# A change to a kernel

A Trainium2 kernel in raw Bass. Each change is traced through the code before it is run; then its result is given, and at the end why.

## The inputs

From the reference program:

~~~python
D_MODEL = 2048
BATCH = 1
SEQ = 512
DEPTH = 1
DEC_BATCH = 1
DEC_SEQ = 64
PAST_LEN = 128
CHUNK = 64
N_META = 16
HEAD_DIM = 64
MIX_WIDTH = D_MODEL
FOX_WIDTH = MIX_WIDTH // 2
SWA_WIDTH = MIX_WIDTH - FOX_WIDTH
N_FOX_HEADS = FOX_WIDTH // HEAD_DIM
N_SWA_HEADS = SWA_WIDTH // HEAD_DIM
N_SWA_KV = N_SWA_HEADS // 4
SWA_GROUP = N_SWA_HEADS // N_SWA_KV
SWA_KV_WIDTH = N_SWA_KV * HEAD_DIM
WINDOW = 128
WINDOW_CHUNKS = WINDOW // CHUNK
N_BUCKETS = 32
MAX_DISTANCE = 128
Q_BLOCK = 128
ALPHA = (2 * DEPTH) ** 0.25
BETA = (8 * DEPTH) ** -0.25
LN_EPS = 1e-5
NEG = -1e30
SCALE = HEAD_DIM ** -0.5
SPLIT_SIZES = (FOX_WIDTH, FOX_WIDTH, FOX_WIDTH, FOX_WIDTH, N_FOX_HEADS,
               SWA_WIDTH, SWA_KV_WIDTH, SWA_KV_WIDTH, SWA_WIDTH)
IN_COLS = sum(SPLIT_SIZES)
kernel_name = "hybrid_fox_swa_streaming_step"
_drawn_inputs = setup_inputs
def setup_inputs(seed: int = 0) -> dict:
    key = jax.random.key(seed)
    ks = jax.random.split(key, 16)
    swa_len = min(WINDOW, PAST_LEN)
    f32 = jnp.float32
    return {
        "x_prompt": jax.random.normal(ks[0], (BATCH, SEQ, D_MODEL), f32),
        "x_sample": jax.random.normal(ks[1], (DEC_BATCH, DEC_SEQ, D_MODEL), f32),
        "cache_fox_k": jax.random.normal(ks[2], (DEPTH, DEC_BATCH, PAST_LEN, N_FOX_HEADS, HEAD_DIM), f32),
        "cache_fox_v": jax.random.normal(ks[3], (DEPTH, DEC_BATCH, PAST_LEN, N_FOX_HEADS, HEAD_DIM), f32),
        "cache_fox_logf": jax.nn.log_sigmoid(2.0 + jax.random.normal(ks[4], (DEPTH, DEC_BATCH, PAST_LEN, N_FOX_HEADS), f32)),
        "cache_swa_k": jax.random.normal(ks[5], (DEPTH, DEC_BATCH, swa_len, N_SWA_KV, HEAD_DIM), f32),
        "cache_swa_v": jax.random.normal(ks[6], (DEPTH, DEC_BATCH, swa_len, N_SWA_KV, HEAD_DIM), f32),
        "meta_tokens": jax.random.normal(ks[7], (N_META, D_MODEL), f32),
        "w_in": jax.random.normal(ks[8], (DEPTH, D_MODEL, IN_COLS), f32) * D_MODEL ** -0.5,
        "b_forget": 2.0 + 0.5 * jax.random.normal(ks[9], (DEPTH, N_FOX_HEADS), f32),
        "swa_sinks": 0.5 * jax.random.normal(ks[10], (DEPTH, N_SWA_HEADS), f32),
        "rel_bias": 0.1 * jax.random.normal(ks[11], (N_BUCKETS, N_SWA_HEADS), f32),
        "w_out": jax.random.normal(ks[12], (DEPTH, MIX_WIDTH, D_MODEL), f32) * (MIX_WIDTH ** -0.5 * BETA),
        "ln_g": 1.0 + 0.05 * jax.random.normal(ks[13], (DEPTH, D_MODEL), f32),
        "ln_b": 0.02 * jax.random.normal(ks[14], (DEPTH, D_MODEL), f32),
    }
def setup_inputs(seed=0):
    import zlib
    import numpy as np
    out = dict(_drawn_inputs(seed))
    spreads = {}
    factors = {'cache_fox_k': 4.382,
     'cache_fox_v': 3.027,
     'cache_fox_logf': 8.0,
     'swa_sinks': 52.661,
     'rel_bias': 24.237,
     'ln_b': 2.793}
    for name, (base, spread) in spreads.items():
        noise = np.random.default_rng([zlib.crc32(name.encode()), seed]).standard_normal(out[name].shape)
        drawn = base * np.exp(spread * noise) if base else spread * noise
        out[name] = __import__('jax').numpy.asarray(drawn.astype(out[name].dtype))
    for name, factor in factors.items():
        out[name] = (out[name] * factor).astype(out[name].dtype)
    return out
~~~

## The kernel

This version passes the check below. Parts that the changes do not touch are left out, as marked.

~~~python
from contextlib import ExitStack
import numpy as np
import concourse.bass as bass
from concourse import mybir
F32 = mybir.dt.float32
F32R = mybir.dt.float32r
ALU = mybir.AluOpType
ACT = mybir.ActivationFunctionType
AX = mybir.AxisListType.X
P = 128
D_MODEL = 2048
SEQ, DEC_SEQ, PAST, N_META = 512, 64, 128, 16
HD, CHUNK = 64, 64
N_HEADS = 16
WINDOW = 128
N_BUCKETS, MAX_DISTANCE = 32, 128
SCALE = HD ** -0.5
ALPHA = 2.0 ** 0.25
LN_EPS = 1e-5
NEG = -1e30
KO = D_MODEL // P
TOK = N_META + SEQ + DEC_SEQ
NQ = SEQ + DEC_SEQ
# ... lines 24 to 26 left out
FOX_PAIRS = SWA_PAIRS = N_HEADS // 2
PAIRS = FOX_PAIRS + SWA_PAIRS
KV_SETS = FOX_PAIRS + 2
PROJ_TILES = 4 * FOX_PAIRS + 2 * 2 + 2 * SWA_PAIRS
NT = D_MODEL // 512
OUT_TILES = 4 * NT
W_TILES = PROJ_TILES + OUT_TILES
W_LEN = KO * P
X_PARTS = 8
# ... lines 36 to 41 stand in the diff
def t5_bucket(rel):
    half, exact = N_BUCKETS // 2, N_BUCKETS // 4
    n = abs(rel)
# ... lines 45 to 57 left out
    def base(g):
        return 12 * g
# ... lines 60 to 77 left out
    def base(g):
        return 10 * g + 2 * FOX_PAIRS
# ... lines 80 to 95 left out
class Stretch:
    def __init__(self, tiles, n0, own=None, pair=None, kv=None, kind=None, g=None, kvs=None,
                 turn_before=None, keep=False, first=False, final=False):
# ... lines 99 to 116 stand in the diff
        self.end = max(self.steps, (self.out_at or 0) + 1)
    def at(self, plan, s):
        return [u for u in range(10) if self.kind and plan[u] == s]
    def bank(self, k, h):
        return h
    def score_bank(self, p):
        return 5 if self.final else 2 + p % 2
    def turn_bank(self, p):
# ... lines 125 to 130 stand in the diff
    with ctx:
        place = [(nc.sbuf_base + 63) // 64 * 64]
        def sb(name, shape, dt, at=None):
            size = int(np.prod(shape[1:])) * 4
            if at is None:
                at = place[0]
                place[0] += (size + 31) // 32 * 32
            return nc.alloc_sbuf_tensor_at(name, shape, dt, offset=at)
        def sem(name):
# ... lines 140 to 145 stand in the diff
        stage_at = place[0]
        x_raw = sb("x_raw", [P, KO, TOK], F32)
        mixT = sb("mixT", [P, KO, TOK], F32, at=stage_at)
        rows = sb("rows", [P, MT, D_MODEL], F32, at=stage_at)
        attention_at = place[0] = stage_at + MT * D_MODEL * 4
# ... lines 151 to 159 left out
        bias = sb("bias", [P, 2, 2 * P], F32)
        o_nat = sb("o_nat", [P, 5, P], F32)
        g_tmp = sb("g_tmp", [P, 2, NQ // 2], F32)
        cq = sb("cq", [P, 5, N_HEADS], F32)
        ident = sb("ident", [P, P], F32)
# ... lines 165 to 172 left out
        wff = o_nat[:, 0:2, :].rearrange("p a b -> p (a b)")
        bias_rows, relT, lfc = pt[0:16, 0, 0:3, :], pt[0:16, 1, 0, 0:32], pt[0:16, 1, 1, :]
        bias_rows = bias_rows.rearrange("p a b -> p (a b)")
# ... lines 176 to 187 stand in the diff
        rel_rows = nc.dram_tensor("rel_rows", [N_HEADS, REL], F32, kind="Internal").ap()
        rel_copies = nc.dram_tensor("rel_copies", [N_HEADS, P, REL], F32, kind="Internal").ap()
        x_loaded = [sem(f"x_loaded{i}") for i in range(X_PARTS)]
        small_loaded = sem("small_loaded")
        w_loaded = [sem("w_loaded0"), sem("w_loaded1")]
        x_high, x_low = sem("x_high"), sem("x_low")
        w_high, w_low = sem("w_high"), sem("w_low")
        projected = [sem("projected0"), sem("projected1")]
        evacuated = [sem("evacuated0"), sem("evacuated1")]
        gates_summed, gate_step, gate_exp = sem("gates_summed"), sem("gate_step"), sem("gate_exp")
        c_ready, c_stored, cq_turned, cq_ready = (sem(n) for n in ("c_ready", "c_stored", "cq_turned", "cq_ready"))
# ... lines 199 to 201 left out
        row_terms_loaded = sem("row_terms_loaded")
        k_cached, v_cached = sem("k_cached"), sem("v_cached")
        k_stored, v_stored, kept_stored = sem("k_stored"), sem("v_stored"), sem("kept_stored")
        pair_terms = sem("pair_terms")
        silu_tanh = sem("silu_tanh")
        scored, score_read, masked, max_ready = sem("scored"), sem("score_read"), sem("masked"), sem("max_ready")
        max_raw, exp_done, sink_done, total_done, recip_done = (
            sem(n) for n in ("max_raw", "exp_done", "sink_done", "total_done", "recip_done"))
        turned, turned_read = sem("turned"), sem("turned_read")
        valued, value_read = sem("valued"), sem("value_read")
        heads_turned, gated = sem("heads_turned"), sem("gated")
# ... lines 213 to 221 stand in the diff
            run(Stretch("vgqk", 0, own=Fox, pair=0, kv=0, first=True))
            with engine.Fori(1, FOX_PAIRS) as g:
                run(Stretch("vgqk", 4 * g, own=Fox, pair=g, kv=g, kind=Fox, g=g - 1, kvs=g))
            for m in range(2):
                first, n0 = FOX_PAIRS + 4 * m, 4 * FOX_PAIRS + 10 * m
                run(Stretch("vgqk", n0, own=Swa, pair=first, kv=FOX_PAIRS + m, kind=Swa if m else Fox,
                            g=first - 1, kvs=FOX_PAIRS + m, turn_before=first - 2 if m else None, keep=True))
# ... lines 229 to 239 stand in the diff
            step = KO // X_PARTS
            for i in range(X_PARTS):
                sp.dma_start(x_raw[:, i * step:(i + 1) * step, :],
                             xT[:, i * step:(i + 1) * step, :]).then_inc(x_loaded[i], 16)
                if i == 3:
                    sp.dma_start(w_raw[0][:], w_all[0]).then_inc(w_loaded[0], 16)
            sp.dma_start(w_raw[1][:], w_all[1]).then_inc(w_loaded[1], 16)
            with sp.Fori(1, W_TILES // 2) as j:
                for i in range(2):
                    sp.wait_ge(w_high, 4 * j + 2 * i - 2)
# ... lines 250 to 267 stand in the diff
                             (sink[:], sinks.partition_broadcast(P))):
                pool.dma_start(dst, src).then_inc(small_loaded, 16)
            pool.dma_start(kept_k, keep_k).then_inc(kept_stored, 16)
            pool.dma_start(kept_v, keep_v).then_inc(kept_stored, 16)
            nc.gpsimd.memset(ident[:], 0.0).then_inc(constants, 1)
            nc.gpsimd.memset(causal[:], 0.0).then_inc(constants, 1)
            pool.wait_ge(constants, 2)
            nc.gpsimd.memset(bias[0:CHUNK, :, 3 * CHUNK:], NEG).then_inc(constants, 1)
            pool.wait_ge(constants, 3)
            nc.gpsimd.memset(bias[CHUNK:P, :, 0:CHUNK], NEG).then_inc(constants, 1)
# ... lines 278 to 295 left out
            def run(st):
                g, kv = st.pair, st.kv
                before = st.kind is not None
                if st.own is Swa and st.kind is Fox:
                    pool.dma_start(rel_copies, rel_rows.rearrange("h (o n) -> h o n", o=1)
                                   .broadcast_to([N_HEADS, P, REL])).then_inc(bias_copied, 16)
                    pool.wait_ge(bias_copied, 16)
                if kv is not None:
                    for h in range(2):
                        pool.wait_ge(evacuated[h], st.n0 + 1)
                    row = (kv if st.own is Fox else kv - FOX_PAIRS) * P
                    out = fvT if st.own is Fox else svT
                    pool.sem_inc(pool_passed, 1)
                    pool.dma_start(out[bass.ds(row, P), :], vT[:]).then_inc(v_stored, 16)
                if st.own is Fox:
                    pool.wait_ge(c_stored, 16)
                    if before:
                        pool.wait_ge(score_read, Fox.base(g))
                    pool.sem_inc(pool_passed, 1)
                    for head in range(2):
                        pool.dma_start(cbc[:, head, :], c_rows[bass.ds(2 * g + head, 1), :]
                                       .rearrange("a n -> (a n)").partition_broadcast(P)
                                       ).then_inc(row_terms_loaded, 16)
                if st.own is Swa:
                    pool.wait_ge(score_read, Swa.base(g))
                    pool.sem_inc(pool_passed, 1)
                    load_bias(g)
                if kv is not None:
                    if before:
                        pool.wait_ge(scored, st.kind.base(st.g) + st.kind.PIECES)
                    pool.sem_inc(pool_passed, 1)
                    pool.dma_start(kc[:], k_cache[bass.ds(kv, 1)].rearrange("a p n -> p (a n)")
                                   ).then_inc(k_cached, 16)
                    if before:
                        pool.wait_ge(valued, 10 * st.g + 10)
                    pool.sem_inc(pool_passed, 1)
                    pool.dma_start(v_nat[:, V_CACHE, :], v_cache[bass.ds(kv, 1)].rearrange("a p n -> p (a n)")
                                   ).then_inc(v_cached, 16)
                    for h in range(2):
                        pool.wait_ge(evacuated[h], st.n0 + len(st.tiles))
                    out = fkT if st.own is Fox else skT
# ... lines 337 to 364 stand in the diff
                act.wait_ge(projected[h], n + 1)
                first, width = span(tile, h)
                src = ps[:, st.bank(k, h), 0:width]
                if tile == "g":
                    nc.scalar.activation(g_tmp[:, h, :], src, ACT.Tanh, scale=0.5).then_inc(silu_tanh, 1)
                elif tile == "q":
                    nc.scalar.activation(qT[:, first - N_META:first - N_META + width], src, ACT.Copy,
                                         scale=SCALE).then_inc(evacuated[h], 1)
                else:
                    dst, stored = (kT, k_stored) if tile == "k" else (vT, v_stored)
# ... lines 375 to 390 left out
            def keep_turned(st, u):
# ... lines 392 to 396 left out
                for i, piece in enumerate(st.kind.blocks(tile)):
# ... lines 398 to 401 left out
                    while j < len(piece):
# ... lines 403 to 406 left out
                        src = ps[0:w, bank, j * P:k * P].rearrange("p (b q) -> p b q", q=P)[:, :, 0:q]
                        ins = nc.scalar.activation(pt[0:w, u % 2, b + j:b + k, 0:q], src, ACT.Copy)
                        j = k
                    ins.then_inc(turned_read, 1)
                    b += len(piece)
            def normalize(st, u):
                index, head = UNITS[u]
                slot, n = u % 5, 10 * st.g + u + 1
                q = P if QTILE[index] < 4 else DEC_SEQ
                act.wait_ge(valued, n)
# ... lines 417 to 423 stand in the diff
                        evacuate(st, k, 0)
                    if r == 0 and 1 <= k <= len(st.tiles):
                        evacuate(st, k - 1, 1)
                    if k < len(st.tiles) and r in (1, 4):
                        n = st.n0 + k
                        weights_high(n + 1, (k + 1) % 2, r // 4,
                                     None if st.first and k == 0 else (projected[1], n))
                    for u in st.at(st.score_at, s - 1):
                        probabilities(st, u)
                    for u in st.at(st.turn_at, s - 1):
# ... lines 434 to 439 stand in the diff
                nc.scalar.activation(xh[:, part, :], x_raw[:, part, :], ACT.Copy).then_inc(x_high, 1)
            for half in range(2):
                weights_high(0, 0, half)
            act.wait_ge(gate_step, 2)
            nc.scalar.activation(e, az, ACT.Exp, scale=-1.0).then_inc(gate_exp, 1)
# ... lines 445 to 472 stand in the diff
                nc.vector.scalar_tensor_tensor(out=at_pair(st.pair, h * (NQ // 2), NQ // 2), in0=g_tmp[:, h, :],
                                               scalar=1.0, in1=ps[:, st.bank(k, h), 0:NQ // 2], op0=ALU.add,
                                               op1=ALU.mult).then_inc(evacuated[h], 1)
            def at_pair(g, first, width):
                return mixT[:, bass.ds(g, 1), first:first + width].rearrange("p a n -> p (a n)")
            def pair_constants(st):
                if st.kind is Fox:
                    nc.vector.tensor_copy(cqp[:, 0:4, :], cq[:, 0:4, bass.ds(2 * st.g, 2)]).then_inc(pair_terms, 1)
                    nc.vector.tensor_copy(cqp[0:DEC_SEQ, 4, :], cq[0:DEC_SEQ, 4, bass.ds(2 * st.g, 2)]
                                          ).then_inc(pair_terms, 1)
                else:
                    src = sink[:, bass.ds(2 * st.g - 2 * FOX_PAIRS, 2)]
# ... lines 485 to 524 left out
            def reciprocals(st, u):
                slot, n = u % 5, 10 * st.g + u + 1
# ... lines 527 to 530 left out
                dve.wait_ge(exp_done, n)
                if st.kind is Swa:
                    dve.wait_ge(sink_done, n - 10 * FOX_PAIRS)
# ... lines 534 to 544 stand in the diff
                                                           (P, 4, 1, 1, 0), (DEC_SEQ, 5, 1, 1, 1))):
                    dve.wait_ge(v_turned, 2 * st.kv + bank + 1)
# ... lines 547 to 553 stand in the diff
                    k, r = divmod(s, STEPS)
                    if r == 4 and k < len(st.tiles) and st.tiles[k] == "g":
                        silu(st, k, 0)
                    if r == 0 and 1 <= k <= len(st.tiles) and st.tiles[k - 1] == "g":
                        silu(st, k - 1, 1)
                    if k < len(st.tiles) and r in (1, 4):
                        weights_low(st.n0 + k + 1, (k + 1) % 2, r // 4)
                    for u in st.at(st.score_at, s):
                        scores(st, u)
# ... lines 563 to 573 stand in the diff
            ins.then_inc(bias_made, 1)
            nc.vector.memset(ones, 1.0).then_inc(ones_made, 1)
            for i in range(X_PARTS):
                part = slice(i * KO // X_PARTS, (i + 1) * KO // X_PARTS)
                dve.wait_ge(x_high, i + 1)
                nc.vector.tensor_tensor(xl[:, part, :], x_raw[:, part, :], xh[:, part, :].bitcast(F32),
                                        ALU.subtract).then_inc(x_low, 1)
# ... lines 581 to 583 left out
            for h in range(2):
                half = slice(h * (TOK // 2), (h + 1) * (TOK // 2))
# ... lines 586 to 606 left out
            for i, (out, src, start) in enumerate((
# ... lines 608 to 612 left out
                nc.vector.tensor_tensor_scan(out, ones[:, 0:n], src, start, ALU.mult, ALU.add).then_inc(c_ready, 1)
            dve.wait_ge(cq_turned, 1)
            nc.vector.tensor_copy(cq[:, 0:4, :], ps[:, O_BANK, 0:64].rearrange("p (a b) -> p a b", b=16)
                                  ).then_inc(cq_ready, 1)
# ... lines 617 to 660 stand in the diff
                n, slot = st.n0 + k, k % 2
                first, width = span(st.tiles[k], h)
                if quarter == 0 and not (st.first and k == 0):
                    pe.wait_ge(evacuated[h], n)
                if h == 0 and quarter % 2 == 0:
                    pe.wait_ge(w_low, 2 * n + quarter // 2 + 1)
                for ko in range(4 * quarter, 4 * quarter + 4):
                    if st.first and k == 0 and h == 0 and ko % 2 == 0:
                        pe.wait_ge(x_low, ko // 2 + 1)
                    w = slice(ko * P, (ko + 1) * P)
                    for i, (a, b) in enumerate(((wh, xh), (wh, xl), (wl, xh))):
                        ins = nc.tensor.matmul(ps[:, st.bank(k, h), 0:width], a[slot][:, w], b[:, ko, first:first + width],
# ... lines 673 to 722 left out
            def values(st, u):
# ... lines 724 to 732 left out
                pe.wait_ge(turned_read, st.kind.base(st.g) + st.kind.first(u) + pieces)
                for j, (_, w, block_) in enumerate(blocks):
                    ins = nc.tensor.matmul(ps[0:q, st.value_bank(u), 0:HD], pt[0:w, u % 2, j, 0:q],
                                           v_nat[0:w, block_, HD * head:HD * head + HD],
                                           start=(j == 0), stop=(j == len(blocks) - 1))
                ins.then_inc(valued, 1)
            def turn_heads(st, g):
                pe.wait_ge(value_read, 10 * g + 10)
                if g is st.turn_before:
# ... lines 742 to 750 stand in the diff
                    pe.wait_ge(evacuated[h], st.n0 + 1)
                if st.kind:
                    pe.wait_ge(gated, 2 * st.g + (0 if st.keep else 2))
                for bank, blocks in enumerate((((0, N_META), (N_META, P), (N_META + P, P), (N_META + 2 * P, P)),
                                               ((N_META + 3 * P, P), (NEW, DEC_SEQ)))):
                    for j, (first, w) in enumerate(blocks):
# ... lines 757 to 762 stand in the diff
                    for u in st.at(st.value_at, s):
                        values(st, u)
                    for u in st.at(st.turn_at, s):
                        turn(st, u)
                    for u in st.at(st.score_at, s):
                        score(st, u)
                    if st.turn_before is not None and s == st.before_at:
                        turn_heads(st, st.turn_before)
                    if s == st.out_at:
                        turn_heads(st, st.g)
                    if s == st.v_at:
# ... lines 774 to 779 stand in the diff
                    pe.wait_ge(x_loaded[ko * X_PARTS // KO], 16)
                for h in range(2):
                    ins = nc.tensor.matmul(ps[0:16, O_BANK + h, 0:TOK // 2], wff[:, ko * 16:(ko + 1) * 16],
                                           x_raw[:, ko, h * (TOK // 2):(h + 1) * (TOK // 2)],
                                           start=(ko == 0), stop=(ko == KO - 1))
            ins.then_inc(gates_summed, 1)
            pe.wait_ge(c_ready, 3)
            pe.wait_ge(constants, 6)
            for index in range(5):
                tile = QTILE[index]
                first, q = (N_META + P * tile, P) if tile < 4 else (NEW + PAST, DEC_SEQ)
                ins = nc.tensor.transpose(ps[0:q, O_BANK, 16 * index:16 * index + 16], cT[:, first:first + q],
# ... lines 792 to 825 stand in the diff
    swa = [8 * m + group * e + p for m in range(2) for p in range(4) for e in range(2)]
    return fox, swa
def kernel(x_prompt, x_sample, cache_fox_k, cache_fox_v, cache_fox_logf, cache_swa_k, cache_swa_v,
# ... lines 829 to 832 left out
    width = N_HEADS * HD
# ... lines 834 to 885 left out
    ins, args = {}, {}
    for name, a in arrays.items():
        ins[f"in_{name}"] = np.ascontiguousarray(a)
        args[name] = nc.dram_tensor(f"in_{name}", a.shape, F32, kind="ExternalInput").ap()
    for name, shape in outputs.items():
        args[name] = nc.dram_tensor(f"out_{name}", shape, F32, kind="ExternalOutput").ap()
# ... lines 892 to 908 left out
~~~

## The check

Each version is built for the chip and then run in the instruction-level simulator with its race detector on. The run must end, and the outputs must be finite and agree with the reference within bounds. A version can fail by a data race, a semaphore race, a deadlock, NaN or inf, wrong values, a read of memory that it has not written, or a refusal by the build. The simulator fills memory that was never written with NaN and refuses most reads of bytes that still belong to an earlier tile.

## Change 1, to the kernel above

~~~diff
--- before.py
+++ after.py
@@ -36,6 +36,9 @@
 MT = 5
 REL = 384
 STEPS = 8
+GROUPS = 4
+OUT_STEPS = KO * MT // GROUPS
+TILE_STEPS = OUT_STEPS // 4
 UNITS = [(index, head) for index in range(5) for head in range(2)]
 QTILE = [3, 2, 1, 0, 4]
 V_NEW, V_CACHE = 5, 6
@@ -99,18 +102,17 @@
         self.tiles, self.n0, self.own, self.pair, self.kv = tiles, n0, own, pair, kv
         self.kind, self.g, self.kvs = kind, g, kvs
         self.turn_before, self.keep, self.first, self.final = turn_before, keep, first, final
-        self.steps = STEPS * len(tiles)
+        self.steps = OUT_STEPS if final else STEPS * len(tiles)
         self.depth = 1 if final else 2
-        if self.steps >= 32:
+        if final:
+            score, turn, value = [[u + c for u in range(10)] for c in (1, 3, 5)]
+        elif self.steps >= 32:
             score, turn, value = [[2 * u + c for u in range(10)] for c in (1, 4, 7)]
-        elif final:
-            score, turn, value = [[u + c for u in range(10)] for c in (1, 3, 5)]
         else:
-            last = self.steps - 1 if tiles else 17
-            score, turn, value = [[min(u + c, last) for u in range(10)] for c in (1, 4, 7)]
+            score, turn, value = [[min(u + c, self.steps - 1) for u in range(10)] for c in (1, 4, 7)]
         self.score_at, self.turn_at, self.value_at = score, turn, value
         self.out_at = None if kind is None or keep else value[-1] + 2
-        self.before_at = 1 if final else 2
+        self.before_at = 0 if final else 2
         self.v_at = None
         if "v" in tiles:
             self.v_at = value[-1] + 3 if kind else 20
@@ -125,6 +127,8 @@
         return 6 if self.final else 4 + p % 2
     def value_bank(self, u):
         return 7 if self.final else 6 + u % 2
+    def heads_bank(self, part):
+        return (6 if self.final else 4) + part
 def build(nc, xT, w_all, w_ff, b_f, lf_cache, k_cache, v_cache, sinks, rel, keep_k, keep_v,
           x_p, x_s, ln_g, ln_b, y_p, y_s, fkT, fvT, lf_out, skT, svT, kept_k, kept_v):
     ctx = ExitStack()
@@ -140,6 +144,7 @@
             return ctx.enter_context(nc.semaphore(name))
         xh = sb("xh", [P, KO, TOK], F32R)
         xl = sb("xl", [P, KO, TOK], F32R)
+        w_raw_at = place[0]
         w_raw = [sb(f"w_raw{i}", [P, W_LEN], F32) for i in range(2)]
         wh = [sb(f"wh{i}", [P, W_LEN], F32R) for i in range(2)]
         wl = [sb(f"wl{i}", [P, W_LEN], F32R) for i in range(2)]
@@ -176,12 +181,15 @@
         z, e, u1, wk, az = (tb[0:16, i, :] for i in range(5))
         ones = cbc[0:16, 0, 0:TOK]
         lfT = kT[0:16, :]
-        gain = sb("gain", [P, D_MODEL], F32, at=attention_at)
-        shift = sb("shift", [P, D_MODEL], F32, at=attention_at + 8192)
-        stats = sb("stats", [P, MT, NT, 6], F32, at=attention_at + 16384)
-        moments = sb("moments", [P, MT, 2], F32, at=attention_at + 17408)
-        rstd = sb("rstd", [P, 3, MT], F32, at=attention_at + 17536)
-        eps = sb("eps", [P, 1], F32, at=attention_at + 17664)
+        more_at, norm_at = attention_at, attention_at + 4 * 4 * W_LEN
+        wh += [sb(f"wh{2 + i}", [P, W_LEN], F32R, at=more_at + 2 * i * 4 * W_LEN) for i in range(2)]
+        wl += [sb(f"wl{2 + i}", [P, W_LEN], F32R, at=more_at + (2 * i + 1) * 4 * W_LEN) for i in range(2)]
+        stats = sb("stats", [P, MT, NT, 6], F32, at=norm_at)
+        moments = sb("moments", [P, MT, 2], F32, at=norm_at + 512)
+        rstd = sb("rstd", [P, 2, MT], F32, at=norm_at + 576)
+        eps = sb("eps", [P, 1], F32, at=norm_at + 640)
+        gain = sb("gain", [P, D_MODEL], F32, at=w_raw_at)
+        shift = sb("shift", [P, D_MODEL], F32, at=w_raw_at + 4 * W_LEN)
         ps = ctx.enter_context(nc.psum_tensor("ps", [P, 8, 512], F32))
         T_BANK, O_BANK = 4, 6
         c_rows = nc.dram_tensor("c_rows", [N_HEADS, C_LEN], F32, kind="Internal").ap()
@@ -213,9 +221,10 @@
         v_turned, v_ready = sem("v_turned"), sem("v_ready")
         mix_high, mix_low = sem("mix_high"), sem("mix_low")
         rows_loaded, norm_loaded = sem("rows_loaded"), sem("norm_loaded")
+        out_tile_done = sem("out_tile_done")
         out_summed, residual, stat_done = sem("out_summed"), sem("residual"), sem("stat_done")
-        norm_step, norm_root, norm_scaled, norm_gained, norm_done = (
-            sem(n) for n in ("norm_step", "norm_root", "norm_scaled", "norm_gained", "norm_done"))
+        moments_ready, root_ready, rstd_ready, eps_ready, centred, normed = (
+            sem(n) for n in ("moments_ready", "root_ready", "rstd_ready", "eps_ready", "centred", "normed"))
         y_stored = sem("y_stored")
         pool_passed, pe_passed = sem("pool_passed"), sem("pe_passed")
         def whole(engine, run):
@@ -229,11 +238,24 @@
                 with engine.Fori(first + 1, first + 4) as g:
                     run(Stretch("gq", 2 * g + (n0 + 2 - 2 * first), own=Swa, pair=g, kind=Swa, g=g - 1,
                                 kvs=FOX_PAIRS + m + 1, turn_before=g - 2, keep=True))
-            run(Stretch("", PROJ_TILES, kind=Swa, g=PAIRS - 1, kvs=KV_SETS, turn_before=PAIRS - 2))
+            run(Stretch("", PROJ_TILES, kind=Swa, g=PAIRS - 1, kvs=KV_SETS, turn_before=PAIRS - 2, final=True))
         def span(kind_of_tile, h):
             if kind_of_tile in "kv":
                 return h * (TOK // 2), TOK // 2
             return N_META + h * (NQ // 2), NQ // 2
+        def out_split(weights, s):
+            t, r = divmod(s, TILE_STEPS)
+            if r in (1, 3):
+                weights(PROJ_TILES + t + 1, (t + 1) % 2, r // 2, out_free(t + 1) if t else None)
+        def out_free(t, back=2):
+            return out_tile_done, t - back + 1
+        def mixed_at(s):
+            last = PAIRS - 1
+            return [k for k in range(1, PAIRS) if s == (k - 1 if k < last else 16)]
+        def last_bank(m):
+            return (MT + m) % 8
+        def row_range(m):
+            return slice(0, P) if m < 4 else slice(P - DEC_SEQ, P)
         block = ctx.enter_context(nc.Block())
         @block.sync
         def _(sp):
@@ -250,18 +272,17 @@
                     sp.wait_ge(w_low, 4 * j + 2 * i - 2)
                     sp.dma_start(w_raw[i][:], w_all[bass.ds(2 * j + i, 1)].rearrange("a p n -> p (a n)")
                                  ).then_inc(w_loaded[i], 16)
-            sp.wait_ge(gated, 2 * PAIRS)
-            sp.wait_ge(v_stored, 16 * KV_SETS)
-            sp.wait_ge(k_stored, 16 * KV_SETS)
-            sp.dma_start(gain[:], ln_g.partition_broadcast(P)).then_inc(norm_loaded, 16)
-            sp.dma_start(shift[:], ln_b.partition_broadcast(P)).then_inc(norm_loaded, 16)
+            for i, (dst, src) in enumerate(((gain, ln_g), (shift, ln_b))):
+                sp.wait_ge(w_high, 2 * (W_TILES - 1 + i))
+                sp.wait_ge(w_low, 2 * (W_TILES - 1 + i))
+                sp.dma_start(dst[:], src.partition_broadcast(P)).then_inc(norm_loaded, 16)
             for m in range(MT):
-                sp.wait_ge(norm_done, m + 1)
-                if m < 4:
-                    sp.dma_start(y_p[m * P:(m + 1) * P, :], rows[:, m, :]).then_inc(y_stored, 16)
-                else:
-                    sp.dma_start(y_s, rows[P - DEC_SEQ:P, m, :]).then_inc(y_stored, 16)
-            sp.wait_ge(y_stored, 16 * MT)
+                for half in range(2):
+                    c = slice(half * (D_MODEL // 2), (half + 1) * (D_MODEL // 2))
+                    sp.wait_ge(normed, 2 * m + half + 1)
+                    out = y_p[m * P:(m + 1) * P, c] if m < 4 else y_s[:, c]
+                    sp.dma_start(out, rows[row_range(m), m, c]).then_inc(y_stored, 16)
+            sp.wait_ge(y_stored, 2 * 16 * MT)
         @block.gpsimd
         def _(pool):
             for dst, src in ((wff, w_ff), (bf[:], b_f), (lfc, lf_cache), (relT, rel),
@@ -337,28 +358,25 @@
                     pool.sem_inc(pool_passed, 1)
                     pool.dma_start(out[bass.ds(row, P), :], kT[:]).then_inc(k_stored, 16)
             whole(pool, run)
-            pool.wait_ge(mix_high, KO)
-            pool.wait_ge(mix_low, KO)
-            for m in range(4):
-                pool.dma_start(rows[:, m, :], x_p[m * P:(m + 1) * P, :]).then_inc(rows_loaded, 16)
-            pool.dma_start(rows[P - DEC_SEQ:P, 4, :], x_s).then_inc(rows_loaded, 16)
             for m in range(MT):
-                r = slice(0, P) if m < 4 else slice(P - DEC_SEQ, P)
-                pool.wait_ge(norm_gained, m + 1)
-                if m:
-                    pool.wait_ge(norm_done, m)
-                nc.gpsimd.tensor_tensor(rows[r, m, :], rows[r, m, :], shift[r, :], ALU.add).then_inc(norm_done, 1)
+                if m in (0, 4):
+                    last = -(-min(m + 4, MT) * D_MODEL // TOK) if m == 0 else KO
+                    pool.wait_ge(mix_high, last)
+                    pool.wait_ge(mix_low, last)
+                src = x_p[m * P:(m + 1) * P, :] if m < 4 else x_s
+                pool.dma_start(rows[row_range(m), m, :], src).then_inc(rows_loaded, 16)
             for s, n in ((v_stored, KV_SETS), (k_stored, KV_SETS), (kept_stored, 2), (lf_stored, 1)):
                 pool.wait_ge(s, 16 * n)
         @block.scalar
         def _(act):
             def weights_high(n, slot, half, free=None):
+                raw = slot % 2
                 if half == 0:
-                    act.wait_ge(w_loaded[slot], 8 * (n - slot) + 16)
+                    act.wait_ge(w_loaded[raw], 8 * (n - raw) + 16)
                     if free is not None:
                         act.wait_ge(*free)
                 a = half * (W_LEN // 2)
-                nc.scalar.activation(wh[slot][:, a:a + W_LEN // 2], w_raw[slot][:, a:a + W_LEN // 2],
+                nc.scalar.activation(wh[slot][:, a:a + W_LEN // 2], w_raw[raw][:, a:a + W_LEN // 2],
                                      ACT.Copy).then_inc(w_high, 1)
             def evacuate(st, k, h):
                 tile, n = st.tiles[k], st.n0 + k
@@ -417,7 +435,12 @@
                 act.wait_ge(recip_done, n)
                 nc.scalar.activation(o_nat[0:q, index, HD * head:HD * head + HD], ps[0:q, st.value_bank(u), 0:HD],
                                      ACT.Copy, scale=recip[0:q, slot:slot + 1]).then_inc(value_read, 1)
+            def mixed_high(ko):
+                act.wait_ge(gated, 2 * ko + 2)
+                nc.scalar.activation(xh[:, ko, 0:NQ], mixT[:, ko, 0:NQ], ACT.Copy).then_inc(mix_high, 1)
             def run(st):
+                if st.final:
+                    mixed_high(0)
                 for s in range(st.end + 1):
                     k, r = divmod(s, STEPS)
                     if r == 4 and k < len(st.tiles):
@@ -434,6 +457,10 @@
                         keep_turned(st, u)
                     for u in st.at(st.value_at, s - 1):
                         normalize(st, u)
+                    if st.final:
+                        out_split(weights_high, s)
+                        for ko in mixed_at(s):
+                            mixed_high(ko)
             for i in range(X_PARTS):
                 part = slice(i * KO // X_PARTS, (i + 1) * KO // X_PARTS)
                 act.wait_ge(x_loaded[i], 16)
@@ -445,28 +472,27 @@
             act.wait_ge(gate_step, 3)
             nc.scalar.activation(az, u1, ACT.Ln).then_inc(gate_exp, 1)
             whole(act, run)
-            for ko in range(KO):
-                act.wait_ge(gated, 2 * ko + 2)
-                nc.scalar.activation(xh[:, ko, 0:NQ], mixT[:, ko, 0:NQ], ACT.Copy).then_inc(mix_high, 1)
-            for t in range(1, OUT_TILES):
+            act.wait_ge(k_stored, 16 * KV_SETS)
+            act.wait_ge(v_stored, 16 * KV_SETS)
+            with act.Fori(1, NT - 1) as nt:
+                for q in range(1, 5):
+                    for half in range(2):
+                        weights_high(PROJ_TILES + 4 * nt + q, q % 4, half, out_free(4 * nt + q))
+            for t in range(4 * NT - 3, 4 * NT):
                 for half in range(2):
-                    weights_high(PROJ_TILES + t, t % 2, half, (out_summed, MT * t))
+                    weights_high(PROJ_TILES + t, t % 4, half, out_free(t, 4))
+            act.wait_ge(eps_ready, 1)
             for m in range(MT):
-                r = slice(0, P) if m < 4 else slice(P - DEC_SEQ, P)
-                act.wait_ge(norm_step, m + 2)
+                r = row_range(m)
+                act.wait_ge(moments_ready, m + 1)
                 nc.scalar.activation(rstd[r, 0, m:m + 1], moments[r, m, 1:2], ACT.Sqrt,
-                                     bias=eps[r, :]).then_inc(norm_root, 1)
-            for m in range(MT):
-                r = slice(0, P) if m < 4 else slice(P - DEC_SEQ, P)
-                act.wait_ge(norm_step, MT + 3 + 2 * m)
-                nc.scalar.activation(rows[r, m, :], rows[r, m, :], ACT.Identity, scale=rstd[r, 1, m:m + 1],
-                                     bias=rstd[r, 2, m:m + 1]).then_inc(norm_scaled, 1)
+                                     bias=eps[r, :]).then_inc(root_ready, 1)
         @block.vector
         def _(dve):
-            def weights_low(n, slot, half):
+            def weights_low(n, slot, half, free=None):
                 dve.wait_ge(w_high, 2 * n + half + 1)
                 a = slice(half * (W_LEN // 2), (half + 1) * (W_LEN // 2))
-                nc.vector.tensor_tensor(wl[slot][:, a], w_raw[slot][:, a], wh[slot][:, a].bitcast(F32),
+                nc.vector.tensor_tensor(wl[slot][:, a], w_raw[slot % 2][:, a], wh[slot][:, a].bitcast(F32),
                                         ALU.subtract).then_inc(w_low, 1)
             def silu(st, k, h):
                 dve.wait_ge(silu_tanh, 2 * st.pair + h + 1)
@@ -534,11 +560,11 @@
                     nc.vector.tensor_tensor(t, t, sink_exp[0:q, slot:slot + 1], ALU.add).then_inc(total_done, 1)
                     dve.wait_ge(total_done, n - 10 * FOX_PAIRS)
                 nc.vector.reciprocal(rc, t).then_inc(recip_done, 1)
-            def gate_heads(g):
+            def gate_heads(st, g):
                 for i, (first, width) in enumerate(((0, SEQ), (SEQ, DEC_SEQ))):
                     dve.wait_ge(heads_turned, 2 * g + i + 1)
                     m = at_pair(g, first, width)
-                    nc.vector.scalar_tensor_tensor(out=m, in0=ps[:, T_BANK + i, 0:width], scalar=0.5, in1=m,
+                    nc.vector.scalar_tensor_tensor(out=m, in0=ps[:, st.heads_bank(i), 0:width], scalar=0.5, in1=m,
                                                    op0=ALU.mult, op1=ALU.mult).then_inc(gated, 1)
             def keep_values(st):
                 for i, (rows_, b0, n, bank, j) in enumerate(((N_META, 0, 1, 0, 0), (P, 1, 3, 0, 1),
@@ -547,7 +573,13 @@
                     nc.vector.tensor_copy(v_nat[0:rows_, b0:b0 + n, :],
                                           ps[0:rows_, T_BANK + bank, j * P:(j + n) * P]
                                           .rearrange("p (b q) -> p b q", q=P)).then_inc(v_ready, 1)
+            def mixed_low(ko):
+                dve.wait_ge(mix_high, ko + 1)
+                nc.vector.tensor_tensor(xl[:, ko, 0:NQ], mixT[:, ko, 0:NQ], xh[:, ko, 0:NQ].bitcast(F32),
+                                        ALU.subtract).then_inc(mix_low, 1)
             def run(st):
+                if st.final:
+                    mixed_low(0)
                 if st.kind:
                     pair_constants(st)
                 for s in range(st.end + 1):
@@ -563,11 +595,15 @@
                     for u in st.at(st.score_at, s - 2):
                         reciprocals(st, u)
                     if st.turn_before is not None and s == st.before_at:
-                        gate_heads(st.turn_before)
+                        gate_heads(st, st.turn_before)
                     if s == st.out_at:
-                        gate_heads(st.g)
+                        gate_heads(st, st.g)
                     if s == st.v_at:
                         keep_values(st)
+                    if st.final:
+                        out_split(weights_low, s)
+                        for ko in mixed_at(s):
+                            mixed_low(ko)
             dve.wait_ge(small_loaded, 5 * 16)
             for a, b, bucket in bias_runs():
                 ins = nc.vector.tensor_copy(bias_rows[:, a:b], relT[:, bucket:bucket + 1].broadcast_to([16, b - a]))
@@ -617,44 +653,56 @@
             nc.vector.tensor_copy(cq[0:DEC_SEQ, 4, :], ps[0:DEC_SEQ, O_BANK, 64:80]).then_inc(cq_ready, 1)
             dve.wait_ge(cq_ready, 2)
             whole(dve, run)
-            for ko in range(KO):
-                dve.wait_ge(mix_high, ko + 1)
-                nc.vector.tensor_tensor(xl[:, ko, 0:NQ], mixT[:, ko, 0:NQ], xh[:, ko, 0:NQ].bitcast(F32),
-                                        ALU.subtract).then_inc(mix_low, 1)
-            nc.vector.memset(eps[:], LN_EPS).then_inc(norm_step, 1)
-            dve.sem_inc(residual, 2 * MT)
-            for nt in range(NT):
-                for t in range(4 * nt + 1, min(4 * nt + 5, OUT_TILES)):
-                    for half in range(2):
-                        weights_low(PROJ_TILES + t, t % 2, half)
+            nc.vector.memset(eps[:], LN_EPS).then_inc(eps_ready, 1)
+            def at_column_tile(m, nt):
+                return rows[row_range(m), m, bass.ds(nt * 512, 512)]
+            def add_residual(nt, m, bank):
+                dve.wait_ge(out_summed, MT * nt + m + 1)
+                row = at_column_tile(m, nt)
+                nc.vector.scalar_tensor_tensor(out=row, in0=row, scalar=ALPHA, in1=ps[row_range(m), bank, :],
+                                               op0=ALU.mult, op1=ALU.add).then_inc(residual, 1)
+            def row_stats(nt, m):
+                dve.wait_ge(residual, MT * nt + m + 1)
+                out = stats[row_range(m), m, bass.ds(nt, 1), :].rearrange("p a b -> p (a b)")
+                nc.vector.bn_stats(out, at_column_tile(m, nt)).then_inc(stat_done, 1)
+            def split_low(t, slot):
+                for half in range(2):
+                    weights_low(PROJ_TILES + t, slot, half)
+            dve.wait_ge(rows_loaded, 16 * MT)
+            with dve.Fori(1, NT - 1) as nt:
                 for m in range(MT):
-                    r = slice(0, P) if m < 4 else slice(P - DEC_SEQ, P)
-                    row = rows[r, m, nt * 512:(nt + 1) * 512]
-                    dve.wait_ge(rows_loaded, 16 * MT)
-                    dve.wait_ge(out_summed, MT * (4 * nt + 4) + m + 1)
-                    nc.vector.scalar_tensor_tensor(out=row, in0=row, scalar=ALPHA,
-                                                   in1=ps[r, (5 * (nt % 2) + m) % 8, :],
-                                                   op0=ALU.mult, op1=ALU.add).then_inc(residual, 1)
-                    dve.wait_ge(residual, 2 * MT + MT * nt + m + 1)
-                    nc.vector.bn_stats(stats[r, m, nt, :], row).then_inc(stat_done, 1)
+                    add_residual(nt - 1, m, m)
+                split_low(4 * nt + 1, 1)
+                for m in range(MT):
+                    row_stats(nt - 1, m)
+                for q in range(2, 5):
+                    split_low(4 * nt + q, q % 4)
+            for q in range(1, 4):
+                split_low(4 * (NT - 1) + q, q)
             for m in range(MT):
-                r = slice(0, P) if m < 4 else slice(P - DEC_SEQ, P)
-                dve.wait_ge(stat_done, MT * NT)
+                add_residual(NT - 2, m, m)
+            for m in range(MT):
+                row_stats(NT - 2, m)
+            for m in range(MT):
+                r = row_range(m)
+                add_residual(NT - 1, m, last_bank(m))
+                row_stats(NT - 1, m)
+                dve.wait_ge(stat_done, MT * (NT - 1) + m + 1)
                 nc.vector.bn_aggr(moments[r, m, :], stats[r, m, :, :].rearrange("p a b -> p (a b)")
-                                  ).then_inc(norm_step, 1)
-            for m in range(MT):
-                r = slice(0, P) if m < 4 else slice(P - DEC_SEQ, P)
-                dve.wait_ge(norm_root, m + 1)
-                nc.vector.reciprocal(rstd[r, 1, m:m + 1], rstd[r, 0, m:m + 1]).then_inc(norm_step, 1)
-                dve.wait_ge(norm_step, MT + 2 + 2 * m)
-                nc.vector.scalar_tensor_tensor(out=rstd[r, 2, m:m + 1], in0=moments[r, m, 0:1], scalar=-1.0,
-                                               in1=rstd[r, 1, m:m + 1], op0=ALU.mult,
-                                               op1=ALU.mult).then_inc(norm_step, 1)
-            dve.wait_ge(norm_loaded, 32)
-            for m in range(MT):
-                r = slice(0, P) if m < 4 else slice(P - DEC_SEQ, P)
-                dve.wait_ge(norm_scaled, m + 1)
-                nc.vector.tensor_tensor(rows[r, m, :], rows[r, m, :], gain[r, :], ALU.mult).then_inc(norm_gained, 1)
+                                  ).then_inc(moments_ready, 1)
+                dve.wait_ge(root_ready, m + 1)
+                nc.vector.reciprocal(rstd[r, 1, m:m + 1], rstd[r, 0, m:m + 1]).then_inc(rstd_ready, 1)
+                dve.wait_ge(norm_loaded, 32)
+                halves = [slice(i * (D_MODEL // 2), (i + 1) * (D_MODEL // 2)) for i in range(2)]
+                for c in halves:
+                    nc.vector.scalar_tensor_tensor(out=rows[r, m, c], in0=rows[r, m, c], scalar=moments[r, m, 0:1],
+                                                   in1=gain[r, c], op0=ALU.subtract,
+                                                   op1=ALU.mult).then_inc(centred, 1)
+                dve.wait_ge(rstd_ready, m + 1)
+                for i, c in enumerate(halves):
+                    dve.wait_ge(centred, 2 * m + i + 1)
+                    nc.vector.scalar_tensor_tensor(out=rows[r, m, c], in0=rows[r, m, c], scalar=rstd[r, 1, m:m + 1],
+                                                   in1=shift[r, c], op0=ALU.mult, op1=ALU.add).then_inc(normed, 1)
         @block.tensor
         def _(pe):
             def project(st, k, h, quarter):
@@ -742,9 +790,9 @@
                     pe.wait_ge(v_ready, 4 * st.kvs)
                 for index in (3, 2, 1, 0):
                     tile = QTILE[index]
-                    ins = nc.tensor.transpose(ps[:, T_BANK, tile * P:(tile + 1) * P], o_nat[:, index, :], ident[:])
+                    ins = nc.tensor.transpose(ps[:, st.heads_bank(0), tile * P:(tile + 1) * P], o_nat[:, index, :], ident[:])
                 ins.then_inc(heads_turned, 1)
-                nc.tensor.transpose(ps[:, T_BANK + 1, 0:DEC_SEQ], o_nat[0:DEC_SEQ, 4, :],
+                nc.tensor.transpose(ps[:, st.heads_bank(1), 0:DEC_SEQ], o_nat[0:DEC_SEQ, 4, :],
                                     ident[0:DEC_SEQ, 0:DEC_SEQ]).then_inc(heads_turned, 1)
             def turn_values(st):
                 for h in range(2):
@@ -757,6 +805,34 @@
                         ins = nc.tensor.transpose(ps[0:w, T_BANK + bank, j * P:(j + 1) * P],
                                                   vT[:, first:first + w], ident[:])
                     ins.then_inc(v_turned, 1)
+            def out_group(tile, slot, ko, m, bank):
+                q0 = m * P if m < 4 else NQ - P
+                k4 = ko % 4
+                w = slice(k4 * 512, (k4 + 1) * 512)
+                for i, (a, b) in enumerate(((xh, wh), (xh, wl), (xl, wh))):
+                    ins = nc.tensor.matmul(ps[:, bank, :], a[:, ko, q0:q0 + P], b[slot][:, w],
+                                           start=(ko == 0 and i == 0), stop=(ko == KO - 1 and i == 2))
+                return ins
+            def out_chunk_waits(t, ko):
+                if ko % 2 == 0:
+                    pe.wait_ge(w_low, 2 * PROJ_TILES + 2 * t + ko % 4 // 2 + 1)
+                pe.wait_ge(mix_low, ko + 1)
+            def out_step(s):
+                for i in range(GROUPS * s, GROUPS * (s + 1)):
+                    ko, m = divmod(i, MT)
+                    t = ko // 4
+                    if m == 0:
+                        out_chunk_waits(t, ko)
+                    if ko == 0:
+                        if m < 2:
+                            pe.wait_ge(evacuated[m], PROJ_TILES)
+                        else:
+                            pe.wait_ge(score_read if m < 4 else turned_read, Swa.base(PAIRS - 1))
+                    ins = out_group(t, t % 2, ko, m, m)
+                    if ko == KO - 1:
+                        ins.then_inc(out_summed, 1)
+                    elif ko % 4 == 3 and m == MT - 1:
+                        ins.then_inc(out_tile_done, 1)
             def run(st):
                 for s in range(st.end):
                     k, r = divmod(s, STEPS)
@@ -774,6 +850,8 @@
                         turn_values(st)
                     if k < len(st.tiles):
                         project(st, k, r // 4, r % 4)
+                    if st.final:
+                        out_step(s)
             pe.wait_ge(small_loaded, 5 * 16)
             for ko in range(KO):
                 if ko % (KO // X_PARTS) == 0:
@@ -792,34 +870,28 @@
                                           ident[0:16, 0:16])
             ins.then_inc(cq_turned, 1)
             whole(pe, run)
-            for h in range(2):
-                pe.wait_ge(evacuated[h], PROJ_TILES)
-            pe.wait_ge(gated, 2 * PAIRS)
-            pe.sem_inc(out_summed, MT)
-            with pe.Fori(0, NT // 2) as j2:
-                for odd in range(2):
-                    for quarter in range(4):
-                        n = PROJ_TILES + 8 * j2 + 4 * odd + quarter
-                        for k4 in range(4):
-                            ko = 4 * quarter + k4
-                            if k4 % 2 == 0:
-                                pe.wait_ge(w_low, 2 * n + k4 // 2 + 1)
-                            pe.wait_ge(mix_low, ko + 1)
-                            for m in range(MT):
-                                if ko == 0:
-                                    if odd:
-                                        ahead = MT + m + 1 if m < 3 else 2 * MT + m - 2
-                                    else:
-                                        ahead = 2 * MT
-                                    pe.wait_ge(residual, 2 * MT * j2 + ahead)
-                                q0 = m * P if m < 4 else NQ - P
-                                bank = (5 * odd + m) % 8
-                                w = slice(k4 * 512, (k4 + 1) * 512)
-                                for i, (a, b) in enumerate(((xh, wh), (xh, wl), (xl, wh))):
-                                    ins = nc.tensor.matmul(ps[:, bank, :], a[:, ko, q0:q0 + P], b[quarter % 2][:, w],
-                                                           start=(ko == 0 and i == 0), stop=(ko == KO - 1 and i == 2))
-                                if k4 == 3:
-                                    ins.then_inc(out_summed, 1)
+            pe.sem_inc(out_tile_done, 1)
+            with pe.Fori(1, NT - 1) as nt:
+                for ko in range(KO):
+                    q = ko // 4
+                    out_chunk_waits(4 * nt + q, ko)
+                    for m in range(MT):
+                        if ko == 0:
+                            pe.wait_ge(residual, MT * (nt - 1) + m + 1)
+                        ins = out_group(4 * nt + q, q, ko, m, m)
+                        if ko == KO - 1:
+                            ins.then_inc(out_summed, 1)
+                        elif ko % 4 == 3 and m == MT - 1:
+                            ins.then_inc(out_tile_done, 1)
+                pe.sem_inc(out_tile_done, 1)
+            for m in range(MT):
+                if last_bank(m) < MT:
+                    pe.wait_ge(residual, MT * (NT - 2) + last_bank(m) + 1)
+                for ko in range(KO):
+                    if m == 0:
+                        out_chunk_waits(4 * (NT - 1) + ko // 4, ko)
+                    ins = out_group(4 * (NT - 1) + ko // 4, ko // 4, ko, m, last_bank(m))
+                ins.then_inc(out_summed, 1)
 def head_columns():
     fox = list(range(N_HEADS))
     group = N_HEADS // 4
~~~

### Trace

1. The hunks in order.
- Constants: OUT_STEPS = 16*5/4 = 20, TILE_STEPS = 5.
- `Stretch`: final plans, `before_at` 0, new `heads_bank` 6/7.
- SBUF: `wh`/`wl` slots 2 and 3 plus norm scratch over the attention area; `gain`/`shift` over `w_raw`.
- Semaphores: `out_tile_done`, the norm set.
- Helpers: `out_split`, `out_free`, `mixed_at`, `last_bank`, `row_range`.
- SP: norm loads, half-row stores. Pool: earlier row loads, shift add removed.
- ACT and DVE: mix splits inside the final stretch, looped weight splits, new norm chain.
- PE: `out_step` in the final stretch, a two-trip `Fori`, then the last column tile on banks 5, 6, 7, 0, 1.

2. Final schedule. Scores run at 1..10, turns at 3..12, values at 5..14, `out_at` = 16, `end` = 20. `out_step` covers i = 0..79, exactly KO*MT. `mixed_at` gives chunk 1 at s=0, chunk 14 at s=13 and chunk 15 at s=16. PE first needs ko=15 at i=75, s=18. Chunk 15 needs `gated` 32, from `gate_heads` at s=16, fed by `turn_heads` after `value_read` 160; ACT normalizes u=9 at s=15. No cycle.

3. Does overwriting `xh` race with projections? ACT evacuates the last q tile's second half after `projected[1]` reaches 52, before `mixed_high(0)`. `xl` follows through `mix_high`. Closed.

4. PSUM banks. Output uses 0..4. The waits are `evacuated[m]` 52 for banks 0 and 1, `score_read` 10*15+16 = 166 for 2 and 3, and `turned_read` 166 for 4. Score bank 5 at s=1 last held a turn; pair 14's values already waited for all its `turned_read` counts. Heads 14 go to banks 6/7 at s=0 after `value_read` 150. The waits inside `turn` are left out, but DVE gates at s=0 and scores at s=1, ACT takes probabilities at s=2, and PE turns at s=3. That chain puts the gate reads first, assuming the elided exponent handshake implied by `max_ready` and `exp_done`. Banks 6/7 at s=16 follow `value_read` 160.

5. Rows over `mixT`. For m=0, `last` = -(-8192//592) = 14; chunks 0..13 cover 8288 elements and rows 0..3 use 8192. Row 4 waits for 16. Closed by those two waits in Pool.

6. Stage buffers. `w_loaded[raw]` 8*(n-raw)+16 gives 448 at n=54, which is 28 loads of 16, right. Gain waits for counts 134, tile 66 finished, and shift for 136. Each is 8192 bytes. Closed.

7. Attention overlay. The four `wh`/`wl` buffers of slots 2 and 3 take 32768 bytes; stats take 480 of 512, moments 40 of 64, rstd 40 of 64. Slot 2 is first written at t=6, behind `out_tile_done` 5. Tile 4's matmuls waited for `residual` 1..5, so DVE had left its attention work, and ACT waited for `k_stored` and `v_stored` 160. Which buffer lies under `eps` is left out.

8. Weight slots inside the final stretch. Output tile 0 (n=52) is in slot 0, prepared by the preceding stretch; PE asks `w_low` 105 and 106. t=1 goes to slot 1 at s=1,3. t=2 goes to slot 0 at s=6 after `out_tile_done` 1, given by the matmul at i=19, s=4. t=3 goes to slot 1 at s=11 after 2 (i=39). t=4 goes to slot 0 at s=16 after 3 (i=59). All three increments ride on matmuls. Closed.

9. First trip of the ACT loop: nt=1, q=1 is t=5, slot 1. The previous reader of slot 1 is t=3, ko 12..15. ACT runs `weights_high(..., out_free(4 * nt + q))`, with `out_free(5)` = (`out_tile_done`, 4). Which instruction makes count 4? For ko=15 the code takes `ins.then_inc(out_summed, 1)`, never the `elif`. The fourth increment is `pe.sem_inc(out_tile_done, 1)` after `whole(pe, run)`, a standalone increment. The Trainium skill's PSUM page states that an increment on a sequencer instruction follows dispatch of earlier engine instructions, not their completion. The i=75..79 matmuls, reading the upper half of `wh[1]`, can still be queued when the count becomes 4.

10. Does another wait cover ACT's write? The store waits concern Pool DMAs. `w_loaded[1]` for n=57 depends on `w_high` and `w_low` of tile 55, which says its split finished, not its use. ACT does not wait for `out_summed`. DVE does: `add_residual(nt - 1, m, m)` takes counts 1..5 before `split_low(4 * nt + 1, 1)`, so `wl[1]` is protected. `wh[1]` is not: ACT may write its lower half, then its upper half, while PE reads the latter.

11. Middle and last. At nt=1, t=8 takes slot 0 after count 7, beyond tile 4. At nt=2, t=9 takes slot 1 after 8; tile 5 is far behind. t=13 waits for 10 and t=14 for 11, matmul counts of tiles 9 and 10. t=15 waits `out_free(15, 4)` = 12, again the standalone increment ending trip nt=2, while slot 3's reader is tile 11, ko 12..15. DVE's `split_low(15, 3)` precedes `add_residual(NT - 2, ...)`, so here `wl[3]` also lacks a completion wait. Same pattern, second place.

12. Deadlock in the tail? PE tile 5 needs `w_low` 115, from DVE after its residual adds, whose `out_summed` 1..5 come at s=18..19. Trip nt=2 needs `residual` 6..10, added at DVE's nt=2 start. The last tile's m=3 uses bank 0 and waits for `residual` 11, which DVE gives after tiles 13..15 are split. Banks 5, 6 and 7 follow `mix_low` 16. No cycle.

13. Norm. (x-mean)*gain, then *rstd+shift, is the same function. `root_ready` follows `moments_ready`, so the mean has landed; `rstd_ready` and `centred` guard the second pass; stores wait for `normed` 2m+half+1. PSUM is one operand of the residual only, and fp32. Legal.

14. Weighing. Banks, overlays and cycles close where printed. One exception is `pe.sem_inc` standing for completion of the matmuls that read `wh[1]` (first) and slot 3 (later). How the simulator orders a standalone increment is not printed; if it waits for the PE to finish, the version passes. By the stated rule nothing orders the `wh[1]` read and write, so the forecast is a data race on SBUF at t=5, with real uncertainty.

Verdict before the run: it fails with a data race (chance of passing: 46 in 100).

### Result

The version failed with a data race.

~~~text
RaceCondition: Single-core race (core 0)
WRITE(wh1_54) without proper synchronization with prior op READ(wh1_54) which is PE instruction #6404, but this WRITE is only synchronized with PE instructions through #6401.
Prior Instruction I-6420 :  PE Matmult out=[dt.float32@ps_set+2048:[[4096, 128], [1, 512]]] in=[dt.float32r@wh1_54_set:[[2048, 128], [1, 512]], dt.float32r@xl_50_set+7552:[[9472, 128], [1, 128]]] start_tensor_calc=False stop_tensor_calc=False tile_size=(128, 128) tile_position=(0, 0) 
Current Instruction I-1400 : ACT Activation wait:S[out_tile_done]>=R[Activation_tmp_1390] out=[dt.float32r@wh1_54_set:[[2048, 128], [1, 1024]]] in=[dt.float32@w_raw1_52_set:[[2048, 128], [1, 1024]], 0, 1, 0] func=ActivationFunctionType.Copy  update:S[w_high]++1
~~~

## Trying a fix

Step 9 found this: ACT instruction I-1400 writes the lower half of `wh[1]` for t=5. PE's #6404 is tile 3's ko=12, m=4 `xl` matmul (7552 = 12*592+448, bank 4). Count 4, a standalone `pe.sem_inc`, proves no completion; step 11's t=15 wait repeats it.

~~~diff
--- before.py
+++ after.py
@@ -247,7 +247,7 @@
             t, r = divmod(s, TILE_STEPS)
             if r in (1, 3):
-                weights(PROJ_TILES + t + 1, (t + 1) % 2, r // 2, out_free(t + 1) if t else None)
-        def out_free(t, back=2):
-            return out_tile_done, t - back + 1
+                weights(PROJ_TILES + t + 1, (t + 1) % 2, r // 2, out_free(0, t) if t else None)
+        def out_free(nt, q):
+            return (out_tile_done, 3 * nt + q) if q else (out_summed, MT * nt)
         def mixed_at(s):
             last = PAIRS - 1
@@ -478,8 +478,8 @@
                 for q in range(1, 5):
                     for half in range(2):
-                        weights_high(PROJ_TILES + 4 * nt + q, q % 4, half, out_free(4 * nt + q))
+                        weights_high(PROJ_TILES + 4 * nt + q, q % 4, half, out_free(nt, q - 1))
             for t in range(4 * NT - 3, 4 * NT):
                 for half in range(2):
-                    weights_high(PROJ_TILES + t, t % 4, half, out_free(t, 4))
+                    weights_high(PROJ_TILES + t, t % 4, half, out_free(*divmod(t - 3, 4)))
             act.wait_ge(eps_ready, 1)
             for m in range(MT):
@@ -871,5 +871,4 @@
             ins.then_inc(cq_turned, 1)
             whole(pe, run)
-            pe.sem_inc(out_tile_done, 1)
             with pe.Fori(1, NT - 1) as nt:
                 for ko in range(KO):
@@ -884,5 +883,4 @@
                         elif ko % 4 == 3 and m == MT - 1:
                             ins.then_inc(out_tile_done, 1)
-                pe.sem_inc(out_tile_done, 1)
             for m in range(MT):
                 if last_bank(m) < MT:
~~~

Both standalone increments go. The t=5, t=9 and t=15 splits wait for `out_summed` 5, 10 and 15, carried by the last matmuls of tiles 3, 7 and 11. `out_tile_done` now gains three per column tile before the last, so the other waits become 4..6, 7..9, then 8 and 9. `wl[3]` is covered through `w_high`. No wait points later in PE's order than before, so no new cycle is expected. The left-out buffer under `stats` and `eps` remains a risk. Chance of passing: 82 in 100.

The patched version passed the check.

The pass confirms that the reads of `wh[1]` now end before ACT's write at tile 5; it was not run on a chip. This cures the fault: every wait keeps the place in PE's order that the change meant, and no overlap is given up. Tile 15's edge was mended in the same patch and tested by no run alone. The forecast's left-out buffer under `stats` and `eps` drew no objection. No further place shows.

## Why change 1 failed

The rule that decides the case comes from the Trainium skill's PSUM page: semaphore operations on the sequencer follow the dispatch of earlier engine instructions, not their completion. The simulator's message agrees with it. A chip could overwrite weights still being read; not run.

Before the change ACT waited for (`out_summed`, MT * t), and PE's matmuls carried the five counts of each output tile. A standalone `pe.sem_inc(out_summed, MT)` came before them as a seed, so from t=2 on each wait still needed all five matmul counts of tile t-2, the last reader of the slot.

The trace in hindsight. Step 9 decided it, with the standalone increment that supplies the count. It named the ko=15 readers; the message names ko=12, same tile, buffer and missing edge. Step 11's second place, tile 15 on slot 3, has the same fault; no run shows it alone. The patched version closes it too. Step 14's doubt about how the simulator treats the increment is settled. Step 4 assumed a left-out handshake and step 7 left the buffer under `eps` open; the passing run raised no objection to either.

To carry over. When a change lets a writer reuse a buffer on a semaphore count, find the instruction that supplies each count, at loop seams above all: a standalone `sem_inc` after matmuls, with no wait or drain before it that covers them, does not show that they have finished reading.
